# Gated-delta triangular inverse: odd chunks moved to the opposite half of the PE array, with paired PSUM banks for the level products

A Trainium2 kernel in raw Bass, reviewed for correctness before it was run.

## The reference

~~~python
import math, functools
import jax, jax.numpy as jnp
from jax import lax
import numpy as np
D_MODEL = 1024
BATCH = 1
SEQ = 512
DEPTH = 2
DEC_BATCH = 8
DEC_SEQ = 8
PAST_LEN = 256
PAGE_SIZE = 128
N_A = DEPTH // 2
N_B = DEPTH - N_A
D_FF = ((8 * D_MODEL // 3 + 127) // 128) * 128
P_DIM = 256
H_A = 8
DK = 128
DV = 128
QKV_DIM = H_A * (2 * DK + DV)
PROJ_A = QKV_DIM + H_A * DV + 2 * H_A
CONV_W = 4
CHUNK = 64
H_B = 16
HD_B = D_MODEL // H_B
Q_BLOCK = 128
SB_BIAS_INIT = -8.0
EPS = 1e-6
kernel_name = "yoco_gdn_stickbreaking_macaron_step"
def _rms_norm(x, g):
    xf = x.astype(jnp.float32)
    y = xf * lax.rsqrt(jnp.mean(xf * xf, axis=-1, keepdims=True) + EPS)
    return (y * g.astype(jnp.float32)).astype(x.dtype)
def _l2norm(x):
    return x * lax.rsqrt(jnp.sum(x * x, axis=-1, keepdims=True) + EPS)
def _swiglu(h, w_in, w_out):
    gu = h @ w_in
    gate, up = gu[..., :D_FF], gu[..., D_FF:]
    return (jax.nn.silu(gate) * up) @ w_out
def _gated_delta_chunked(q, k, v, g, beta, s0):
    f32 = jnp.float32
    bsz, t_len, h, dk = q.shape
    dv = v.shape[-1]
    c = min(CHUNK, t_len)
    pad = (-t_len) % c
    q = _l2norm(q.astype(f32)) * (dk ** -0.5)
    k = _l2norm(k.astype(f32))
    v = v.astype(f32)
    g = g.astype(f32)
    beta = beta.astype(f32)
    if pad:
        pw = ((0, 0), (0, pad), (0, 0), (0, 0))
        q, k, v = jnp.pad(q, pw), jnp.pad(k, pw), jnp.pad(v, pw)
        g, beta = jnp.pad(g, pw[:3]), jnp.pad(beta, pw[:3])
    n = (t_len + pad) // c
    def blk(t):
        return jnp.moveaxis(t.reshape((bsz, n, c, h) + t.shape[3:]), 3, 1)
    q, k, v, g, beta = blk(q), blk(k), blk(v), blk(g), blk(beta)
    gc = jnp.cumsum(g, axis=-1)
    incl = jnp.tril(jnp.ones((c, c), dtype=bool))
    strict = jnp.tril(jnp.ones((c, c), dtype=bool), -1)
    diff = gc[..., :, None] - gc[..., None, :]
    decay = jnp.where(incl, jnp.exp(jnp.where(incl, diff, 0.0)), 0.0)
    kb = k * beta[..., None]
    m = jnp.where(strict, jnp.einsum('bhnid,bhnjd->bhnij', kb, k) * decay, 0.0)
    eye = jnp.eye(c, dtype=f32)
    rhs = jnp.concatenate([v * beta[..., None], kb * jnp.exp(gc)[..., None]], axis=-1)
    sol = lax.linalg.triangular_solve(eye + m, rhs, left_side=True, lower=True,
                                      unit_diagonal=True)
    u, w = sol[..., :dv], sol[..., dv:]
    qk = jnp.where(incl, jnp.einsum('bhnid,bhnjd->bhnij', q, k) * decay, 0.0)
    q_dec = q * jnp.exp(gc)[..., None]
    k_dec = k * jnp.exp(gc[..., -1:] - gc)[..., None]
    g_tot = jnp.exp(gc[..., -1])
    def step(s, xs):
        u_n, w_n, qk_n, qd_n, kd_n, gt_n = xs
        v_new = u_n - jnp.einsum('bhck,bhkv->bhcv', w_n, s)
        o_n = (jnp.einsum('bhck,bhkv->bhcv', qd_n, s)
               + jnp.einsum('bhcs,bhsv->bhcv', qk_n, v_new))
        s = s * gt_n[..., None, None] + jnp.einsum('bhck,bhcv->bhkv', kd_n, v_new)
        return s, o_n
    xs = tuple(jnp.moveaxis(t, 2, 0) for t in (u, w, qk, q_dec, k_dec, g_tot))
    s_fin, o = lax.scan(step, s0.astype(f32), xs)
    o = jnp.moveaxis(jnp.moveaxis(o, 0, 2), 1, 3).reshape(bsz, n * c, h, dv)[:, :t_len]
    return o, s_fin
def _gdn_mixer(h, conv_prev, s0, w_in, w_conv, a_log, dt_bias, o_norm, w_out):
    bsz, t_len, _ = h.shape
    proj = h @ w_in
    qkv = proj[..., :QKV_DIM]
    gate = proj[..., QKV_DIM:QKV_DIM + H_A * DV]
    a_in = proj[..., QKV_DIM + H_A * DV:QKV_DIM + H_A * DV + H_A]
    b_in = proj[..., QKV_DIM + H_A * DV + H_A:]
    xp = jnp.concatenate([conv_prev.astype(qkv.dtype), qkv], axis=1)
    conv = xp[:, 0:t_len] * w_conv[0]
    for j in range(1, CONV_W):
        conv = conv + xp[:, j:j + t_len] * w_conv[j]
    conv = jax.nn.silu(conv)
    new_conv = xp[:, t_len:]
    q = conv[..., :H_A * DK].reshape(bsz, t_len, H_A, DK)
    k = conv[..., H_A * DK:2 * H_A * DK].reshape(bsz, t_len, H_A, DK)
    v = conv[..., 2 * H_A * DK:].reshape(bsz, t_len, H_A, DV)
    beta = jax.nn.sigmoid(b_in.astype(jnp.float32))
    g = -jnp.exp(a_log.astype(jnp.float32)) * jax.nn.softplus(
        a_in.astype(jnp.float32) + dt_bias.astype(jnp.float32))
    o, s_new = _gated_delta_chunked(q, k, v, g, beta, s0)
    o = _rms_norm(o.astype(h.dtype), o_norm) * jax.nn.silu(gate.reshape(bsz, t_len, H_A, DV))
    return o.reshape(bsz, t_len, H_A * DV) @ w_out, new_conv, s_new.astype(h.dtype)
def _stick_breaking(q, k, v, bias, q_start):
    f32 = jnp.float32
    t_q = q.shape[1]
    qb = min(Q_BLOCK, t_q)
    scale = HD_B ** -0.5
    bias_f = bias.astype(f32)[None, :, None, None]
    outs = []
    for s0 in range(0, t_q, qb):
        s1 = min(s0 + qb, t_q)
        n_keys = q_start + s1
        kb, vb = k[:, :n_keys], v[:, :n_keys]
        z = jnp.einsum('bqhd,bkhd->bhqk', q[:, s0:s1].astype(f32), kb.astype(f32)) * scale + bias_f
        q_pos = q_start + s0 + jnp.arange(s1 - s0)
        k_pos = jnp.arange(n_keys)
        mask = k_pos[None, :] < q_pos[:, None]
        log_keep = jnp.where(mask, jax.nn.log_sigmoid(-z), 0.0)
        after = lax.cumsum(log_keep, axis=3, reverse=True) - log_keep
        att = jnp.where(mask, jnp.exp(jax.nn.log_sigmoid(z) + after), 0.0)
        outs.append(jnp.einsum('bhqk,bkhd->bqhd', att.astype(v.dtype), vb))
    return jnp.concatenate(outs, axis=1)
def _sb_mixer(h, k_all, v_all, q_start, w_q, bias, w_o):
    bsz, t_len, _ = h.shape
    q = (h @ w_q).reshape(bsz, t_len, H_B, HD_B)
    o = _stick_breaking(q, k_all, v_all, bias, q_start)
    return o.reshape(bsz, t_len, H_B * HD_B) @ w_o
def _trunk(x, p, conv0, rec0, k_past, v_past, w):
    bsz, t_len, _ = x.shape
    q_start = 0 if k_past is None else k_past.shape[1]
    convs, recs = [], []
    k_all = v_all = k_new = v_new = None
    for i in range(DEPTH):
        x = x + 0.5 * _swiglu(_rms_norm(x, w['ffn1_norm'][i]), w['ffn1_w_in'][i], w['ffn1_w_out'][i])
        h = _rms_norm(x, w['mix_norm'][i])
        if i < N_A:
            y, c_new, s_new = _gdn_mixer(h, conv0[i], rec0[i], w['a_w_in'][i], w['a_conv'][i],
                                         w['a_A_log'][i], w['a_dt_bias'][i], w['a_o_norm'][i],
                                         w['a_w_out'][i])
            convs.append(c_new)
            recs.append(s_new)
        else:
            y = _sb_mixer(h, k_all, v_all, q_start, w['b_w_q'][i - N_A], w['b_bias'][i - N_A],
                          w['b_w_o'][i - N_A])
        x = x + y
        x = x + 0.5 * _swiglu(_rms_norm(x, w['ffn2_norm'][i]), w['ffn2_w_in'][i], w['ffn2_w_out'][i])
        x = x + (p[i] @ w['ple_w_in'][i]) * jax.nn.sigmoid(
            _rms_norm(x, w['ple_norm'][i]) @ w['ple_w_gate'][i])
        if i == N_A - 1:
            kv = _rms_norm(x, w['kv_norm']) @ w['w_kv']
            k_new = kv[..., :H_B * HD_B].reshape(bsz, t_len, H_B, HD_B)
            v_new = kv[..., H_B * HD_B:].reshape(bsz, t_len, H_B, HD_B)
            if k_past is None:
                k_all, v_all = k_new, v_new
            else:
                k_all = jnp.concatenate([k_past.astype(k_new.dtype), k_new], axis=1)
                v_all = jnp.concatenate([v_past.astype(v_new.dtype), v_new], axis=1)
    y = _rms_norm(x, w['final_norm'])
    return y, jnp.stack(convs), jnp.stack(recs), k_new, v_new
def setup_inputs(seed: int = 0) -> dict:
    key = jax.random.key(seed)
    keys = iter(jax.random.split(key, 48))
    f32 = jnp.float32
    def nrm(shape, scale=1.0):
        return jax.random.normal(next(keys), shape, f32) * scale
    def gain(shape):
        return 1.0 + 0.02 * jax.random.normal(next(keys), shape, f32)
    n_pages = PAST_LEN // PAGE_SIZE
    n_used = DEC_BATCH * n_pages
    n_phys = n_used + max(1, n_used // 4)
    page_table = jax.random.permutation(next(keys), n_phys)[:n_used].reshape(
        DEC_BATCH, n_pages).astype(jnp.int32)
    dt = jax.random.uniform(next(keys), (N_A, H_A), f32, minval=0.001, maxval=0.1)
    return {
        'x_prompt': nrm((BATCH, SEQ, D_MODEL)),
        'x_sample': nrm((DEC_BATCH, DEC_SEQ, D_MODEL)),
        'cache_k': nrm((n_phys, PAGE_SIZE, H_B, HD_B)),
        'cache_v': nrm((n_phys, PAGE_SIZE, H_B, HD_B)),
        'state_conv': nrm((N_A, DEC_BATCH, CONV_W - 1, QKV_DIM)),
        'state_rec': nrm((N_A, DEC_BATCH, H_A, DK, DV), 0.1),
        'page_table': page_table,
        'p_prompt': nrm((DEPTH, BATCH, SEQ, P_DIM)),
        'p_sample': nrm((DEPTH, DEC_BATCH, DEC_SEQ, P_DIM)),
        'ffn1_norm': gain((DEPTH, D_MODEL)),
        'ffn1_w_in': nrm((DEPTH, D_MODEL, 2 * D_FF), D_MODEL ** -0.5),
        'ffn1_w_out': nrm((DEPTH, D_FF, D_MODEL), D_FF ** -0.5),
        'mix_norm': gain((DEPTH, D_MODEL)),
        'ffn2_norm': gain((DEPTH, D_MODEL)),
        'ffn2_w_in': nrm((DEPTH, D_MODEL, 2 * D_FF), D_MODEL ** -0.5),
        'ffn2_w_out': nrm((DEPTH, D_FF, D_MODEL), D_FF ** -0.5),
        'ple_w_in': nrm((DEPTH, P_DIM, D_MODEL), P_DIM ** -0.5),
        'ple_norm': gain((DEPTH, D_MODEL)),
        'ple_w_gate': nrm((DEPTH, D_MODEL, D_MODEL), D_MODEL ** -0.5),
        'a_w_in': nrm((N_A, D_MODEL, PROJ_A), D_MODEL ** -0.5),
        'a_conv': nrm((N_A, CONV_W, QKV_DIM), CONV_W ** -0.5),
        'a_A_log': jnp.log(jax.random.uniform(next(keys), (N_A, H_A), f32, minval=1.0, maxval=16.0)),
        'a_dt_bias': dt + jnp.log(-jnp.expm1(-dt)),
        'a_o_norm': gain((N_A, DV)),
        'a_w_out': nrm((N_A, H_A * DV, D_MODEL), (H_A * DV) ** -0.5),
        'kv_norm': gain((D_MODEL,)),
        'w_kv': nrm((D_MODEL, 2 * H_B * HD_B), D_MODEL ** -0.5),
        'b_w_q': nrm((N_B, D_MODEL, H_B * HD_B), D_MODEL ** -0.5),
        'b_bias': SB_BIAS_INIT + 0.5 * jax.random.normal(next(keys), (N_B, H_B), f32),
        'b_w_o': nrm((N_B, H_B * HD_B, D_MODEL), (H_B * HD_B) ** -0.5),
        'final_norm': gain((D_MODEL,)),
    }
def reference(x_prompt, x_sample, cache_k, cache_v, state_conv, state_rec, page_table,
              p_prompt, p_sample, ffn1_norm, ffn1_w_in, ffn1_w_out, mix_norm, ffn2_norm,
              ffn2_w_in, ffn2_w_out, ple_w_in, ple_norm, ple_w_gate, a_w_in, a_conv, a_A_log,
              a_dt_bias, a_o_norm, a_w_out, kv_norm, w_kv, b_w_q, b_bias, b_w_o, final_norm):
    w = dict(ffn1_norm=ffn1_norm, ffn1_w_in=ffn1_w_in, ffn1_w_out=ffn1_w_out,
             mix_norm=mix_norm, ffn2_norm=ffn2_norm, ffn2_w_in=ffn2_w_in,
             ffn2_w_out=ffn2_w_out, ple_w_in=ple_w_in, ple_norm=ple_norm,
             ple_w_gate=ple_w_gate, a_w_in=a_w_in, a_conv=a_conv, a_A_log=a_A_log,
             a_dt_bias=a_dt_bias, a_o_norm=a_o_norm, a_w_out=a_w_out, kv_norm=kv_norm,
             w_kv=w_kv, b_w_q=b_w_q, b_bias=b_bias, b_w_o=b_w_o, final_norm=final_norm)
    bp = x_prompt.shape[0]
    conv0_p = [jnp.zeros((bp, CONV_W - 1, QKV_DIM), x_prompt.dtype) for _ in range(N_A)]
    rec0_p = [jnp.zeros((bp, H_A, DK, DV), x_prompt.dtype) for _ in range(N_A)]
    y_prompt, conv_prompt, rec_prompt, k_prompt, v_prompt = _trunk(
        x_prompt, p_prompt, conv0_p, rec0_p, None, None, w)
    db, n_pages = page_table.shape
    k_past = cache_k[page_table].reshape(db, n_pages * cache_k.shape[1], H_B, HD_B)
    v_past = cache_v[page_table].reshape(db, n_pages * cache_v.shape[1], H_B, HD_B)
    conv0_s = [state_conv[i] for i in range(N_A)]
    rec0_s = [state_rec[i] for i in range(N_A)]
    y_sample, conv_sample, rec_sample, k_sample, v_sample = _trunk(
        x_sample, p_sample, conv0_s, rec0_s, k_past, v_past, w)
    return (y_prompt, y_sample, conv_prompt, rec_prompt, k_prompt, v_prompt,
            conv_sample, rec_sample, k_sample, v_sample)
_drawn_inputs = setup_inputs
def setup_inputs(seed=0):
    import zlib
    import numpy as np
    out = dict(_drawn_inputs(seed))
    spreads = {}
    factors = {'cache_k': 6.458,
     'cache_v': 5.067,
     'ffn1_norm': 4.573,
     'ffn2_norm': 6.459,
     'ple_norm': 200.0,
     'a_o_norm': 5.499,
     'kv_norm': 7.838,
     'b_w_q': 5.923,
     'b_bias': 8.0,
     'b_w_o': 3.625,
     'final_norm': 21.015}
    for name, (base, spread) in spreads.items():
        noise = np.random.default_rng([zlib.crc32(name.encode()), seed]).standard_normal(out[name].shape)
        drawn = base * np.exp(spread * noise) if base else spread * noise
        out[name] = __import__('jax').numpy.asarray(drawn.astype(out[name].dtype))
    for name, factor in factors.items():
        out[name] = (out[name] * factor).astype(out[name].dtype)
    return out
~~~

## The kernel before

This version passed the check below.

Parts that the change does not touch are left out, as marked.

~~~python
from contextlib import ExitStack
import concourse.bass as bass
from concourse import mybir
F32 = mybir.dt.float32
F32R = mybir.dt.float32r
I32 = mybir.dt.int32
ALU = mybir.AluOpType
ACT = mybir.ActivationFunctionType
ds = bass.ds
P = 128
NEG_BIG = -1.0e30
SOFTPLUS_CAP = 40.0
EPS = 1e-6
SLOT = 2048
class Step:
    def __init__(self, kind, stats=False, after=None, sums=False, fills=(), layer=0, units=0, ka=0, kb=0, loads=None,
                 view=None, rhs=None, into=None, dst=None, scale=1.0, coef=1.0, end=False, first=0, alone=False):
        self.kind = kind
        self.stats = stats
        self.after = after
        self.sums = sums
        self.fills = fills
# ... lines 23 to 30 left out
def program(nc, A, O):
    _, TP, D = A["x_prompt"].shape
    NB, TD, _ = A["x_sample"].shape
    TS = NB * TD
    T = TP + TS
    HC = T // 2
    C0 = 320
    KD = D // P
    FF = A["ffn1_w_in"].shape[2] // 2
    FT = FF // P
    PK = A["p_prompt"].shape[-1] // P
    QKV = A["a_conv"].shape[-1]
    CT = QKV // P
    HA = A["a_A_log"].shape[-1]
    CW = A["a_conv"].shape[1]
    CP = CW - 1
    DH = P
    PROJ = A["a_w_in"].shape[-1]
    HB = A["b_bias"].shape[-1]
    HD = D // HB
    PT = TP // P
    NT = PT + 1
    NPG = A["page_table"].shape[1]
    NPHYS, PGS = A["cache_k"].shape[:2]
    assert (T, HC, KD, HA, CW, PK, NPG, HD, PGS, TS) == (576, 288, 8, 8, 4, 2, 2, 64, 128, 64) and CT == 3 * HA
    XP = CP + TP + NB * (CP + TD)
    XC = XP - CP
    GROUPS = [(0, KD), (KD, KD), (2 * KD, FT - 2 * KD)]
    AB0 = PROJ - P
    RB = 96
    NR = P - RB
    RA = NR - 2 * HA
    ctx = ExitStack()
    with ctx:
# ... lines 65 to 79 left out
        def sem(name):
            return ctx.enter_context(nc.semaphore(name))
# ... lines 82 to 187 left out
        ps = ctx.enter_context(nc.psum_tensor("ps", [P, 8, 512], F32))
        flat = ps[:].rearrange("p b n -> p (b n)")
        PARTS = ((0, C0), (C0, T))
        TILE = tuple(flat[:, 1024 * m + 512 - C0:1024 * m + 512 - C0 + T] for m in range(2))
        STAT = ps[:, 4:6, 0:HC]
        PIN = flat[:, 3 * 1024 + 512 - C0:3 * 1024 + 512 - C0 + T]
        QUARTERS = (slice(0, P // 2), slice(P // 2, P))
        TOP, BOTTOM = QUARTERS
        def halves(ap):
            return ap.rearrange("p (c n) -> p c n", c=2)
        def seqs(ap, n=TD):
            return ap.rearrange("p (b t) -> p b t", t=n)
        raw_in = [sem("raw_in0"), sem("raw_in1")]
# ... lines 201 to 282 left out
        EARLY_FILLS = 7
        SETUP_FILLS = 10
# ... lines 285 to 287 left out
        HX, HID, PR = (hx_hi, hx_lo), (hid_hi, hid_lo), (p_hi, p_lo)
# ... lines 289 to 402 left out
        def split_lo(dve, target, m):
# ... lines 404 to 409 left out
            nc.vector.tensor_tensor(w_lo[:, m, 0:k], s.view(m, slot), w_hi[:, m, 0:k].bitcast(F32),
                                    ALU.subtract).then_inc(w_lo_done, 1)
            if s.kind == "ple":
                dve.wait_ge(pw_hi_done, i * 4 + (KD * s.n["ple"] + 2 * r + m + 1))
                nc.vector.tensor_tensor(pw_lo[:, m], pin_view((s.n["unit"] + r) % 2, m), pw_hi[:, m].bitcast(F32),
                                        ALU.subtract).then_inc(pw_lo_done, 1)
        def load_unit(sp, s, i, r):
            slot, landed = slot_of(s, r)
# ... lines 418 to 505 left out
        LEVELS = 7
        S_LEVELS = 3
# ... lines 508 to 522 left out
        NG = HA // 2
# ... lines 524 to 561 left out
        C_G, C_B = RA, NR + RA + HA
        C_E, C_S = PT * HA, 2 * PT * HA
        squared = [gates[:, HA // 2 + j] for j in range(4)], [sqb[:, 0], sqb[:, 1], ssum[:], std[:]]
        sum_s, std16 = gates[:, HA - 2], gates[:, HA - 1]
        SQUARE_SUMS = ps[:, 6:8, 0:HC]
        r = Region(scratch0, hx1)
        names = ("knT", "kbT", "qnT", "swap0", "dx", "mt", "x", "xt", "vb", "swap1", "kd", "qkm")
        lane = [{n: r.take(f"{n}{a}", [P, PT, P]) for n in names} for a in range(2)]
        for a in range(2):
            lane[a]["vn"] = r.take(f"vn{a}", [P, P])
            lane[a]["wn"], lane[a]["eb"] = lane[a]["x"], lane[a]["mt"]
            for name, of, half in (("mtc", "mt", 0), ("mt_off", "mt", 1), ("xc", "x", 0), ("xtc", "x", 1), ("A", "kbT", 0), ("mo", "dx", 0)):
                lane[a][name] = lane[a][of][:].rearrange("p i c -> p (i c)")[:, half * PT * P // 2:(half + 1) * PT * P // 2] \
                    .rearrange("p (i c) -> p i c", i=PT)
        def qd_of(a, hp):
            return lane[a][f"swap{hp % 2}"]
        def kbg_of(a, hp):
            return lane[a][f"swap{(hp + 1) % 2}"]
        r = Region(split0, split1)
        over_k = Region(r.at, split1)
# ... lines 582 to 603 left out
            osq[h] = r.take(f"osq{h}", [P, T])
        osq[5] = Region(small1, room).take("osq5", [P, T])
        normed = [osq[h] for h in (2, 3, 6, 7)]
        FIRST_SUMS, LAST_SUMS = (0, 1, 4, 5), (2, 3, 6, 7)
        SQUARED = (0, 1, 4, 5, 2, 3, 6, 7)
        o_sums = osq[5]
        O_SUMS = ps[:, 2:6:3, 0:HC]
        S_BANK = (6, 7)
        READ_BANK, ROWS_BANK, OUT_BANK = (6, 6, 6, 2), (7, 7, 7, 5), (6, 6, 6, 2)
        SW = NB * 2 * TD + (NB - 1) * 2 * TD
        def st(h):
            return qkv[:, HA + 2 * h:HA + 2 * h + 2, 0:TP].rearrange("p c (b d) -> p c b d", d=DH)
        def st1(h, b):
            return qkv[:, HA + 2 * h + b // PT, (b % PT) * DH:(b % PT + 1) * DH]
        def bank(n, k=1):
            return ps[:, n] if k == 1 else ps[:, n:n + k].rearrange("p b n -> p (b n)")
        def quarters_of(ap):
            return ap[:, 0:PT * P // 2].rearrange("p (i c) -> p i c", i=PT)
        def lane_bank(a, j):
            return bank(3 * a + j)
        def by_head(ap):
            return ap.rearrange("p (h t) -> p h t", h=HA)
        def cnt(hp, a, per_head, n):
            return hp * (2 * per_head) + (2 * n + a + 1)
        def of_group(t, q):
            return t[:, q:HA:NG]
        def sample_state(q, h):
            return 2 * q + h // NG
        gdn_step = [t for t in plan if t.kind == "gdn"][0]
        new_rows_step = [t for t in plan if t.kind == "newrows"][0]
        AB_ROWS = slice(RB, P)
        def square(act, c):
            b, j = c // 4, c % 4
            act.wait_ge(conv_done, 2 * c + 2)
            if b >= 2:
                act.wait_ge(g["summed"], b - 1)
            nc.scalar.activation(squared[b % 2][j], qkv[:, c], ACT.Square).then_inc(g["square"], 1)
        def softplus_exp(act):
            R = AB_ROWS
# ... lines 643 to 700 left out
        def log_decays(dve):
            R = AB_ROWS
# ... lines 703 to 869 left out
        def gdn_pool(pool, s):
            def mask(hp, a, level):
                L = lane[a]
# ... lines 873 to 875 left out
                elif level == 1:
                    pool.wait_ge(g["xtu"], cnt(hp, a, LEVELS, 0))
                    pool.wait_ge(g["xtr"], hp * 2 + (a + 1))
                    if hp == 0:
                        done(f"zero{a}", nc.gpsimd.memset(L["xt"][:, :, TOP], 0.0))
                else:
                    pool.wait_ge(g["am"], cnt(hp, a, LEVELS - 1, level - 2))
                nc.gpsimd.tensor_tensor(L["mo"], L["mtc"], lm[:, level].unsqueeze(1).to_broadcast((P, PT, P // 2)),
                                        ALU.mult).then_inc(g["mo"], 1)
            def decay_states(q, h):
                pool.wait_ge(sample_states_in[q], 64)
# ... lines 887 to 895 left out
            def gated(h):
                pool.wait_ge(g["osq"], SQUARED.index(h) + 1)
                nc.gpsimd.tensor_tensor(qkv[:, h], qkv[:, h], gates[:, h], ALU.mult).then_inc(g["og"], 1)
            pool.wait_ge(g["summed"], 4)
# ... lines 900 to 902 left out
            for hp in range(NG):
# ... lines 904 to 922 left out
                if hp + 1 < NG:
                    queries_decayed(hp + 1)
            pool.wait_ge(g["dtm"], HA * (LEVELS - 1))
            nc.gpsimd.memset(inv[:].bitcast(F32), 0.0).then_inc(g["og"], 1)
            pool.wait_ge(g["su"], HA * PT)
# ... lines 928 to 930 left out
        def gdn_act(act, s):
# ... lines 932 to 943 left out
            def sample_level(level, b):
                after(act, f"am{level}_s")
                done(f"acp{level}_s", nc.scalar.activation(A_s[0:TS], by_head(bank(S_BANK[b])[0:TS]), ACT.Copy))
            def sample_solved():
                after(act, "wm_s")
# ... lines 949 to 952 left out
            def decays(hp):
                for a in range(2):
                    act.wait_ge(g["bcg"], hp * 2 + (a + 1))
                    nc.scalar.activation(lane[a]["eb"][:], bank(S_BANK[a]), ACT.Exp).then_inc(g["eb"], 1)
            def decay_matrix(hp, a):
                L, h = lane[a], 2 * hp + a
                after(act, "ncst")
                act.wait_ge(g["masked"], h + 1)
# ... lines 961 to 966 left out
            def rows_by_token(hp):
                def scaled(dst, j, c):
                    for i in range(PT):
                        last = nc.scalar.activation(dst[:, i], lane_bank(0, j)[:, i * P:(i + 1) * P], ACT.Copy, scale=c(i))
                    return last
                after(act, "be0", "exk0")
                act.wait_ge(g["kt"], hp * 2 + 1)
                scaled(kbg_of(0, hp), 2, lambda i: bec[:, i * HA + 2 * hp:i * HA + 2 * hp + 1])
                scaled(lane[0]["kd"], 2, lambda i: kdc[:, i * HA + 2 * hp:i * HA + 2 * hp + 1]).then_inc(g["by_scalar"], 1)
                act.wait_ge(g["vt"], hp * 2 + 1)
                scaled(lane[0]["vb"], 0, lambda i: tokc[:, i, C_B + 2 * hp:C_B + 2 * hp + 1]).then_inc(g["by_scalar"], 1)
            decays(0)
            decay_matrix(0, 0)
            decay_matrix(0, 1)
            for hp in range(NG):
                rows_by_token(hp)
                if hp == 1:
                    sample_level(1, 1)
                for level in range(1, LEVELS):
                    for a in range(2):
                        act.wait_ge(g["am"], cnt(hp, a, LEVELS - 1, level - 1))
                        Q = BOTTOM if level == LEVELS - 1 else slice(0, P)
                        nc.scalar.activation(lane[a]["A"][Q], quarters_of(lane_bank(a, 1))[Q], ACT.Copy).then_inc(g["acp"], 1)
                    if hp == NG - 1 and level <= 4:
                        if level == 1:
                            act.wait_ge(g["ocp"], PT * (HA - 2))
                            after(act, "osum1_s")
                        o_square(FIRST_SUMS[level - 1])
                    if (hp, level) == (0, 2):
                        sample_decay()
                        sample_decay_matrix()
                    if (hp, level) == (0, 6):
                        sample_first_inverse()
                    if (hp, level) == (1, 2):
                        sample_level(2, 0)
                    if (hp, level) == (1, 4):
                        sample_solved()
                for a in range(2):
                    act.wait_ge(g["wm"], hp * 2 + (a + 1))
                    nc.scalar.activation(lane[a]["wn"][:], lane_bank(a, 2), ACT.Copy, scale=-1.0).then_inc(g["wn"], 1)
                for i in range(PT):
                    for a in range(2):
                        act.wait_ge(g["vm"], cnt(hp, a, PT, i))
                        nc.scalar.activation(lane[a]["vn"][:], lane_bank(a, 0)[:, 0:P], ACT.Copy).then_inc(g["vcp"], 1)
                    last_step = hp + 1 < NG and i == PT - 1
                    if last_step:
                        decay_matrix(hp + 1, 0)
                    for a in range(2):
                        act.wait_ge(g["su"], cnt(hp, a, PT, i))
                        nc.scalar.activation(qkv[:, 2 * hp + a, i * P:(i + 1) * P], lane_bank(a, 1)[:, 0:P], ACT.Copy
                                             ).then_inc(g["ocp"], 1)
                    if (hp, i) == (NG - 1, 0):
                        act.wait_ge(g["dtm"], HA * (LEVELS - 1))
                        after(act, "osum2_s")
                        o_square(2)
# ... lines 1022 to 1030 left out
            done("osums", nc.scalar.activation(halves(o_sums[:]), O_SUMS, ACT.Copy))
            next_step = plan[plan.index(s) + 1]
            after(act, "su7_s")
            split_hi(act, (next_step, 0, 0), 0)
# ... lines 1035 to 1047 left out
        def gdn_dve(dve, s):
# ... lines 1049 to 1056 left out
            S = slice(0, TS)
# ... lines 1058 to 1114 left out
            def sample_level2():
                after(dve, "dtm2_s")
                done("xtu2_s", tt(xt_s[S], xt_s[S], by_head(bank_b[S]), ALU.subtract))
            def sample_read(q):
                after(dve, f"sw{q}_s", "utc_s")
# ... lines 1120 to 1143 left out
            def queries(hp):
                for a in range(2):
                    h = 2 * hp + a
                    dve.wait_ge(g["bcq"], h + 1)
                    stt(cols(lane[a]["qnT"][:]), qkv[:, h, 0:TP], DH ** -0.5, bank(S_BANK[a]), ALU.mult, ALU.mult).then_inc(g["qn"], 1)
            def keys_normed(hp):
                for a in range(2):
                    h = 2 * hp + a
                    dve.wait_ge(g["bck"], h + 1)
                    tt(cols(lane[a]["knT"][:]), qkv[:, h + HA, 0:TP], lane_bank(a, 2), ALU.mult).then_inc(g["kn"], 1)
            def keys_weighted(hp):
                for a in range(2):
                    L, h = lane[a], 2 * hp + a
                    dve.wait_ge(g["kn"], h + 1)
                    dve.wait_ge(g["bcb"], h + 1)
                    tt(cols(L["kbT"][:]), cols(L["knT"][:]), lane_bank(a, 2), ALU.mult).then_inc(g["kb"], 1)
            sample_spread()
            queries(0)
            keys_normed(0)
            keys_weighted(0)
            for hp in range(NG):
                for a in range(2):
                    L, n = lane[a], hp * 2 + (a + 1)
                    dve.wait_ge(g["kk"], n)
                    dve.wait_ge(g["dexp"], n)
                    dve.wait_ge(g["qd"], n)
                    kk = t4(bank(S_BANK[a]))
                    tt(L["mtc"][TOP], kk[TOP, :, TOP], L["dx"][TOP, :, TOP], ALU.mult)
                    tt(L["mtc"][BOTTOM], kk[BOTTOM, :, BOTTOM], L["dx"][BOTTOM, :, BOTTOM], ALU.mult)
                    tt(L["mt_off"][TOP], kk[TOP, :, BOTTOM], L["dx"][TOP, :, BOTTOM], ALU.mult).then_inc(g["mt"], 1)
                    dve.wait_ge(g["qk"], n)
                    tt(L["qkm"][:], t4(lane_bank(a, 1)), L["dx"][:], ALU.mult).then_inc(g["qkm"], 1)
                for a in range(2):
                    L = lane[a]
                    dve.wait_ge(g["mo"], cnt(hp, a, LEVELS - 1, 0))
                    one = ident_c[:].unsqueeze(1).to_broadcast((P, PT, P // 2))
                    tt(L["xtc"], one, L["mo"], ALU.subtract).then_inc(g["xtu"], 1)
                    dve.wait_ge(g["xtr"], hp * 2 + (a + 1))
                    tt(L["xc"], one, quarters_of(lane_bank(a, 1)), ALU.subtract).then_inc(g["xc"], 1)
                L, h = lane[1], hp * 2 + 1
                dve.wait_ge(g["kt"], h + 1)
                tt(kbg_of(1, hp)[:], t4(lane_bank(1, 2)), col(bec[:, 0:C_E], h), ALU.mult)
                tt(L["kd"][:], t4(lane_bank(1, 2)), col(kdc[:, 0:C_E], h), ALU.mult).then_inc(g["by_vector"], 1)
                dve.wait_ge(g["vt"], h + 1)
                tt(L["vb"][:], t4(lane_bank(1, 0)), tokc[:, 0:PT, C_B + h:C_B + h + 1].to_broadcast((P, PT, P)),
                   ALU.mult).then_inc(g["by_vector"], 1)
                for level in range(1, LEVELS):
                    for a in range(2):
                        L = lane[a]
                        dm, dtm = quarters_of(lane_bank(a, 2)), quarters_of(lane_bank(a, 0))
                        if level < LEVELS - 1:
                            Q = TOP if level == LEVELS - 2 else slice(0, P)
                            dve.wait_ge(g["dm"], cnt(hp, a, LEVELS - 2, level - 1))
                            tt(L["xc"][Q], L["xc"][Q], dm[Q], ALU.subtract).then_inc(g["xu"], 1)
                        dve.wait_ge(g["dtm"], cnt(hp, a, LEVELS - 1, level - 1))
                        if level < LEVELS - 2:
                            tt(L["xtc"], L["xtc"], dtm, ALU.subtract).then_inc(g["xtu"], 1)
                        elif level == LEVELS - 2:
                            tt(L["xt"][TOP, :, TOP], L["xtc"][TOP], dtm[TOP], ALU.subtract)
                            tt(L["xt"][BOTTOM, :, BOTTOM], L["xtc"][BOTTOM], dtm[BOTTOM], ALU.subtract).then_inc(g["xtu"], 1)
                        else:
                            nc.vector.tensor_scalar(L["xt"][TOP, :, BOTTOM], dtm[TOP], -1.0, None, ALU.mult).then_inc(g["xtu"], 1)
                    if (hp, level) == (0, 1):
                        sample_normed()
                    if (hp, level) == (0, 2):
                        sample_decayed()
                    if (hp, level) == (0, 3):
                        sample_masked()
                    if (hp, level) == (0, 4):
                        sample_values()
                    if (hp, level) == (0, 5):
                        sample_keys()
                        sample_level0()
                    if (hp, level) == (1, 1):
                        sample_level1()
                    if (hp, level) == (1, 3):
                        sample_level2()
                    if (hp, level) == (1, 5):
# ... lines 1222 to 1257 left out
                for i in range(PT):
                    for a in range(2):
# ... lines 1260 to 1262 left out
                        if i == 0:
                            nc.vector.tensor_copy(state[:, a], lane_bank(a, 1)[:, P:2 * P]).then_inc(g["su"], 1)
                        else:
                            stt(state[:, a], state[:, a], est[:, C_E + i * HA + 2 * hp + a:C_E + i * HA + 2 * hp + a + 1],
                                lane_bank(a, 1)[:, P:2 * P], ALU.mult, ALU.add).then_inc(g["su"], 1)
                    if early and i == 0:
                        keys_normed(hp + 1)
# ... lines 1270 to 1280 left out
                    if (hp, i) == (3, 3):
                        sample_update(3)
                        sample_update(7)
            next_step = plan[plan.index(s) + 1]
            after(dve, "ostd0", "ostd1")
            done("orec0", nc.vector.reciprocal(rs_c[:, 0:PT * HA], std_c[:, 0:PT * HA]))
            done("orec1", nc.vector.reciprocal(rs_c[0:TS, PT * HA:], std_c[0:TS, PT * HA:]))
            split_lo(dve, (next_step, 0, 0), 0)
            after(dve, "ihi0", "ihi1")
            done("ilo0", tt(inv[32:64, 0:P], bank(5)[0:32, 0:P], inv[0:32, 0:P].bitcast(F32), ALU.subtract))
            done("ilo1", tt(inv[32:32 + HA, P:], bank(5)[0:HA, P:P + TS], inv[0:HA, P:].bitcast(F32), ALU.subtract))
            dve.wait_ge(sample_states_out, 32 * (HA - 1))
            for h in range(HA + 1):
# ... lines 1294 to 1302 left out
                if h:
                    dve.wait_ge(hid_hi_done, s.n["hid"] + h)
                    tt(hid_lo[:, h - 1], normed[(h - 1) % 4][:], hid_hi[:, h - 1].bitcast(F32), ALU.subtract).then_inc(hid_done, 1)
                if h == 4:
                    split_lo(dve, (next_step, 0, 0), 1)
        def norm_bank(h):
            return bank(2 + h % 5)
        def norm_spread(pe, h):
            if h >= 5:
                pe.wait_ge(g["of"], 2 * (h - 5) + 2)
            for i in range(PT):
                pick = e32_r[0:64, HA * i + h:HA * i + h + 1].to_broadcast((64, P))
                last = nc.tensor.matmul(norm_bank(h)[:, i * P:(i + 1) * P], pick, inv[:, 0:P], start=True, stop=True)
            last.then_inc(g["bco"], 1)
        def sample_norm_spread(pe):
            for h in range(HA):
                last = nc.tensor.matmul(bank(7)[:, h * TS:(h + 1) * TS], e32_r[0:64, h:h + 1].to_broadcast((64, P)), inv[:, P:],
                                        start=True, stop=True)
            done("o_sample_scales", last)
        def gdn_pe(pe, s):
            mm, tr = nc.tensor.matmul, nc.tensor.transpose
            def col(a, j, i):
                return lane_bank(a, j)[:, i * P:(i + 1) * P]
            def quarter(a, j, i, Q):
                return lane_bank(a, j)[Q, i * P // 2:(i + 1) * P // 2]
            pe.wait_ge(evac[0], s.n["unit"])
            pe.wait_ge(evac[1], s.n["eb"])
            for par in range(2):
                pe.wait_ge(tok_ev[par], (s.n["tok"] + 1 - par) // 2)
            bank_a, bank_b = bank(S_BANK[0]), bank(S_BANK[1])
            def heads(name, out, lhs, rhs, which=range(HA), w=TS, rows_=TS):
                for x, h in enumerate(which):
                    last = mm(out[0:rows_, x * w:(x + 1) * w], lhs(h), rhs(h), start=True, stop=True)
                done(name, last)
            def turned(name, out, src, which=range(HA), w=TS):
                for x, h in enumerate(which):
                    last = tr(out[0:TS, x * w:(x + 1) * w], src(h), ident[0:src(h).shape[0], 0:src(h).shape[0]])
                done(name, last)
            def spread(out, src, p0, n):
                return mm(out, ones[p0:p0 + n], src[p0:p0 + n].rearrange("p h t -> p (h t)"), start=True, stop=True)
            def sample_norms():
                after(pe, "mq_s", "mk_s", "mg_s", "mb_s")
                spread(bank_a, dx_s, 0, 2 * HA)
                done("bcqk_s", spread(bank_b, mt_s, 0, 2 * HA))
# ... lines 1347 to 1363 left out
            def sample_am(level, out):
                after(pe, f"mo{level}_s", "xc_s" if level == 1 else f"xu{level - 1}_s")
                heads(f"am{level}_s", out, lambda h: mo_s[0:TS, h], lambda h: x_s[0:TS, h])
            def sample_dm(level):
                after(pe, f"acp{level}_s", f"xtu{level - 1}_s" if level > 1 else "xt0_s")
                if level < S_LEVELS - 1:
                    heads(f"dm{level}_s", bank_a, lambda h: xt_s[0:TS, h], lambda h: A_s[0:TS, h])
                heads(f"dtm{level}_s", bank_b, lambda h: A_s[0:TS, h], lambda h: xt_s[0:TS, h])
            def sample_solve():
                after(pe, f"xtu{S_LEVELS - 1}_s")
                heads("wm_s", bank_a, lambda h: kbg_s[:, h], lambda h: xt_s[0:TS, h], rows_=P)
                heads("ut_s", bank_b, lambda h: vb_s[:, h], lambda h: xt_s[0:TS, h], rows_=P)
# ... lines 1376 to 1397 left out
            def sample_update(q, h):
# ... lines 1399 to 1403 left out
                for half in range(2):
                    R = slice(half * TS // 2, (half + 1) * TS // 2)
# ... lines 1406 to 1416 left out
            def spread_rows(out, p0, c, stop=True):
                R = slice(p0 // 64 * 64, p0 // 64 * 64 + 64)
# ... lines 1419 to 1422 left out
            def spread_keys(hp):
                for a in range(2):
                    if hp:
                        pe.wait_ge(g["wn"], 2 * (hp - 1) + a + 1)
                    spread_rows(lane_bank(a, 2), 0, HA + 2 * hp + a).then_inc(g["bck"], 1)
            def spread_decays(hp):
                for a in range(2):
# ... lines 1430 to 1436 left out
            def spread_betas(hp):
                for a in range(2):
                    pe.wait_ge(g["kn"], 2 * hp + a + 1)
                    spread_rows(lane_bank(a, 2), 64, 2 * hp + a).then_inc(g["bcb"], 1)
            def keys_read(hp, a):
                pe.wait_ge(g[("by_scalar", "by_vector")[a]], hp * 2 + 1)
            def values_read(hp, a):
                pe.wait_ge(g[("by_scalar", "by_vector")[a]], hp * 2 + 2)
            def first_factor(hp, a):
                pe.wait_ge(g["mo"], cnt(hp, a, LEVELS - 1, 0))
                pe.wait_ge(g["qkm"], hp * 2 + (a + 1))
                for i in range(PT):
                    for Q in QUARTERS:
                        last = mm(quarter(a, 1, i, Q), lane[a]["mo"][Q, i], ident[Q, Q], start=True, stop=True)
                last.then_inc(g["xtr"], 1)
            spread_queries(0)
# ... lines 1453 to 1456 left out
            for hp in range(NG):
                for a in range(2):
                    L, n = lane[a], hp * 2 + (a + 1)
                    pe.wait_ge(g["dexp"], n)
                    pe.wait_ge(g["kb"], n)
# ... lines 1462 to 1469 left out
                for a in range(2):
                    for i in range(PT):
                        last = tr(col(a, 2, i), lane[a]["knT"][:, i], ident[:])
                    last.then_inc(g["kt"], 1)
                first_factor(hp, 0)
# ... lines 1475 to 1477 left out
                    last.then_inc(g["vt"], 1)
                first_factor(hp, 1)
                pe.wait_ge(g["mt"], hp * 2 + 2)
                if hp == 0:
                    sample_norms()
                if hp == 1:
                    sample_am(1, bank_b)
                if hp == 2:
                    sample_output(0)
                if hp == 3:
                    sample_update(1, 1)
                for level in range(1, LEVELS):
                    for a in range(2):
                        L = lane[a]
                        if level < LEVELS - 1:
                            pe.wait_ge(g["mo"], cnt(hp, a, LEVELS - 1, level))
                        if level == 1:
                            pe.wait_ge(g["xc"], hp * 2 + (a + 1))
                        else:
                            pe.wait_ge(g["xu"], cnt(hp, a, LEVELS - 2, level - 2))
                        for i in range(PT):
                            if level == LEVELS - 1:
                                last = mm(quarter(a, 1, i, BOTTOM), L["mt_off"][TOP, i], L["xc"][TOP, i], start=True, stop=True)
                                continue
                            for Q in QUARTERS:
                                last = mm(quarter(a, 1, i, Q), L["mo"][Q, i], L["xc"][Q, i], start=True, stop=True)
                        last.then_inc(g["am"], 1)
                    if (hp, level) == (0, 2):
                        sample_decays()
                    if (hp, level) == (0, 3):
                        sample_products()
                    if (hp, level) == (0, 4):
                        sample_values()
                    if (hp, level) == (0, 5):
                        sample_keys()
                    if (hp, level) == (0, 6):
                        sample_first_inverse()
                    if (hp, level) == (1, 1):
                        sample_dm(1)
                    if (hp, level) == (1, 2):
                        sample_am(2, bank_a)
                    if (hp, level) == (1, 3):
                        sample_dm(2)
                    if (hp, level) == (1, 4):
# ... lines 1522 to 1541 left out
                        sample_new_rows(2)
                    if (hp, level) == (3, 5):
                        sample_output(2)
                    if (hp, level) == (3, 6):
                        sample_update(2, 2)
                    for a in range(2):
                        L = lane[a]
                        pe.wait_ge(g["acp"], cnt(hp, a, LEVELS - 1, level - 1))
                        pe.wait_ge(g["xtu"], cnt(hp, a, LEVELS, level - 1))
                        if level == 1:
                            values_read(hp, a)
                        if level == LEVELS - 1:
                            for i in range(PT):
                                last = mm(quarter(a, 0, i, TOP), L["A"][BOTTOM, i], L["xt"][BOTTOM, i, BOTTOM], start=True, stop=True)
                            last.then_inc(g["dtm"], 1)
                            continue
                        for i in range(PT):
                            for Q in QUARTERS[0:1 + (level < LEVELS - 2)]:
                                last = mm(quarter(a, 2, i, Q), L["xtc"][Q, i], L["A"][Q, i], start=True, stop=True)
                        last.then_inc(g["dm"], 1)
                        for i in range(PT):
                            for Q in QUARTERS:
                                last = mm(quarter(a, 0, i, Q), L["A"][Q, i], L["xtc"][Q, i], start=True, stop=True)
                        last.then_inc(g["dtm"], 1)
                for a in range(2):
                    L = lane[a]
                    pe.wait_ge(g["xtu"], cnt(hp, a, LEVELS, LEVELS - 1))
                    after(pe, f"zero{a}")
                    for i in range(PT):
                        last = mm(col(a, 2, i), kbg_of(a, hp)[:, i], L["xt"][:, i], start=True, stop=True)
                    last.then_inc(g["wm"], 1)
                early = hp + 1 < NG
                if early:
                    after(pe, ("xc_s", "vnc0_s", "osum1_s")[hp])
                    spread_queries(hp + 1)
                for i in range(PT):
                    for a in range(2):
                        L = lane[a]
                        if i:
                            pe.wait_ge(g["vcp"], cnt(hp, a, PT, i - 1))
                            pe.wait_ge(g["su"], cnt(hp, a, PT, i - 1))
                        last = mm(col(a, 0, 0), L["xt"][:, i], L["vb"][:, i], start=True, stop=i == 0)
                        if i == 1:
                            pe.wait_ge(g["wn"], hp * 2 + (a + 1))
# ... lines 1586 to 1588 left out
                    for a in range(2):
                        L = lane[a]
# ... lines 1591 to 1634 left out
        NP = HB // 2
        HS = 2 * TS
        PGC = HB * TD
        ZW = 5 * 512
# ... lines 1639 to 1647 left out
        NQ = NP * NB * 2 * TD
# ... lines 1649 to 1684 left out
        O_BANK, K_BANK, PAGE_BANK = 5, 6, 7
        page_banks = [PAGE_BANK] * (NB - 1) + [4]
        BANK_A, BANK_B, BANK_C = (0, 1024), (512, 1536), 2048
        QC = TP // 2
# ... lines 1689 to 1723 left out
        def attend_pool(pool, s):
# ... lines 1725 to 1732 left out
            def low_parts(n, banks, g):
                for first in banks:
# ... lines 1735 to 1738 left out
                    nc.gpsimd.tensor_tensor(bank_of(ls_lo[:, n % 2], first), bank_of(ls[:, n % 2], first),
                                            bank_of(ls_hi[:, n % 2], first).bitcast(F32), ALU.subtract).then_inc(at["lo"], 1)
            for m in range(2):
                pool.wait_ge(evac[m], s.n["unit"] if m == 0 else s.n["eb"])
# ... lines 1743 to 1877 left out
        def attend_dve(dve, s):
# ... lines 1879 to 1909 left out
            def page_sums(n):
# ... lines 1911 to 1920 left out
                dve.wait_ge(at["att_tr"], n)
                tt(att_page[n][:], page_z(n), r_page[n][:], ALU.subtract).then_inc(at["sub_page"], 1)
            def page_keys(n):
                dve.wait_ge(at["att_tr"], n + 1)
# ... lines 1925 to 1955 left out
            for n in range(NP - 1):
# ... lines 1957 to 1981 left out
                dve.wait_ge(hid_hi_done, s.n["hid"] + n + 1)
                tt(hid_lo[:, n, 0:TP], ps[:, O_BANK], hid_hi[:, n, 0:TP].bitcast(F32), ALU.subtract).then_inc(hid_done, 1)
                if n:
                    page_output(n - 1)
# ... lines 1986 to 2002 left out
            dve.wait_ge(hid_hi_done, s.n["hid"] + NP)
            tt(hid_lo[:, NP - 1, 0:TP], ps[:, O_BANK], hid_hi[:, NP - 1, 0:TP].bitcast(F32), ALU.subtract).then_inc(hid_done, 1)
            page_output(NP - 2)
            page_keys(NP - 1)
# ... lines 2007 to 2275 left out
        HALF_D = D // 2
# ... lines 2277 to 2498 left out
        def _(act):
# ... lines 2500 to 2504 left out
            for s in plan:
                def body(i, r, split):
                    N = unit_no(s, i, r)
# ... lines 2508 to 2627 left out
        def _(dve):
# ... lines 2629 to 2631 left out
            for s in plan:
                def body(i, r, split):
                    N = unit_no(s, i, r)
# ... lines 2635 to 2639 left out
                    if s.kind == "gu":
# ... lines 2641 to 2656 left out
                        nc.vector.tensor_tensor(hid_lo[:, ds(u, 1)], hid_f[:].unsqueeze(1), hid_hi[:, ds(u, 1)].bitcast(F32),
                                                ALU.subtract).then_inc(hid_done, 1)
                        move_rows(dve, s, 0, fills_at(s, u, 1))
                    elif s.kind == "upd":
# ... lines 2661 to 2756 left out
                elif s.kind == "p":
# ... lines 2758 to 2766 left out
                    for k in range(PK):
                        dve.wait_ge(p_hi_done, PK * s.layer + k + 1)
                        nc.vector.tensor_tensor(p_lo[:, k], p_f[s.layer][:, k], p_hi[:, k].bitcast(F32), ALU.subtract).then_inc(p_done, 1)
                elif s.kind == "gdn":
                    gdn_dve(dve, s)
# ... lines 2772 to 2865 left out
_OUTS = ["y_prompt", "y_sample", "conv_prompt", "rec_prompt", "k_prompt", "v_prompt",
         "conv_sample", "rec_sample", "k_sample", "v_sample"]
def kernel(**inputs):
# ... lines 2869 to 2874 left out
    for name, value in inputs.items():
        a = _np.ascontiguousarray(value)
        arrays[f"in_{name}"] = a
        ins[name] = nc.dram_tensor(f"in_{name}", a.shape, _mybir.dt.from_np(a.dtype), kind="ExternalInput").ap()
# ... lines 2879 to 2887 left out
    outs = {n: nc.dram_tensor(f"out_{n}", tuple(shapes[n]), F32, kind="ExternalOutput").ap() for n in _OUTS}
# ... lines 2889 to 2892 left out
~~~

## The change

Each inverse level before the last multiplies 64x64 diagonal blocks for four chunks per head. The change sends odd chunks' products to the opposite partition half and to a second PSUM bank, so that neighbouring small matmuls use all four 64x64 quarters of the PE array. `A` and `xtc` hold odd chunks with their halves exchanged, while `xc` and `mo` keep the old layout. The exchange is undone when the compact transposed inverse is spread into `xt`. ScalarE and VectorE read both banks in one instruction through `pairs_of`.

~~~diff
--- before.py
+++ after.py
@@ -618,8 +618,12 @@
         def bank(n, k=1):
             return ps[:, n] if k == 1 else ps[:, n:n + k].rearrange("p b n -> p (b n)")
         def quarters_of(ap):
             return ap[:, 0:PT * P // 2].rearrange("p (i c) -> p i c", i=PT)
+        def pairs_of(a):
+            return ps[:, 3 * a + 1:3 * a + 3, 0:PT * P // 4].rearrange("p e (x c) -> p x e c", x=PT // 2)
+        def by_pair(ap):
+            return ap.rearrange("p (x e) c -> p x e c", e=2)
         def lane_bank(a, j):
             return bank(3 * a + j)
         def by_head(ap):
             return ap.rearrange("p (h t) -> p h t", h=HA)
@@ -984,10 +988,12 @@
                     sample_level(1, 1)
                 for level in range(1, LEVELS):
                     for a in range(2):
                         act.wait_ge(g["am"], cnt(hp, a, LEVELS - 1, level - 1))
-                        Q = BOTTOM if level == LEVELS - 1 else slice(0, P)
-                        nc.scalar.activation(lane[a]["A"][Q], quarters_of(lane_bank(a, 1))[Q], ACT.Copy).then_inc(g["acp"], 1)
+                        if level == LEVELS - 1:
+                            nc.scalar.activation(lane[a]["A"][BOTTOM], quarters_of(lane_bank(a, 1))[BOTTOM], ACT.Copy).then_inc(g["acp"], 1)
+                        else:
+                            nc.scalar.activation(by_pair(lane[a]["A"]), pairs_of(a), ACT.Copy).then_inc(g["acp"], 1)
                     if hp == NG - 1 and level <= 4:
                         if level == 1:
                             act.wait_ge(g["ocp"], PT * (HA - 2))
                             after(act, "osum1_s")
@@ -1176,9 +1182,12 @@
                 for a in range(2):
                     L = lane[a]
                     dve.wait_ge(g["mo"], cnt(hp, a, LEVELS - 1, 0))
                     one = ident_c[:].unsqueeze(1).to_broadcast((P, PT, P // 2))
-                    tt(L["xtc"], one, L["mo"], ALU.subtract).then_inc(g["xtu"], 1)
+                    half = one[:, 0:PT // 2]
+                    tt(L["xtc"][:, 0::2], half, L["mo"][:, 0::2], ALU.subtract)
+                    tt(L["xtc"][BOTTOM, 1::2], half[TOP], L["mo"][TOP, 1::2], ALU.subtract)
+                    tt(L["xtc"][TOP, 1::2], half[BOTTOM], L["mo"][BOTTOM, 1::2], ALU.subtract).then_inc(g["xtu"], 1)
                     dve.wait_ge(g["xtr"], hp * 2 + (a + 1))
                     tt(L["xc"], one, quarters_of(lane_bank(a, 1)), ALU.subtract).then_inc(g["xc"], 1)
                 L, h = lane[1], hp * 2 + 1
                 dve.wait_ge(g["kt"], h + 1)
@@ -1189,19 +1198,23 @@
                    ALU.mult).then_inc(g["by_vector"], 1)
                 for level in range(1, LEVELS):
                     for a in range(2):
                         L = lane[a]
-                        dm, dtm = quarters_of(lane_bank(a, 2)), quarters_of(lane_bank(a, 0))
+                        dm, dtm = pairs_of(a), quarters_of(lane_bank(a, 0))
                         if level < LEVELS - 1:
                             Q = TOP if level == LEVELS - 2 else slice(0, P)
                             dve.wait_ge(g["dm"], cnt(hp, a, LEVELS - 2, level - 1))
-                            tt(L["xc"][Q], L["xc"][Q], dm[Q], ALU.subtract).then_inc(g["xu"], 1)
+                            xc = by_pair(L["xc"])[Q]
+                            tt(xc, xc, dm[Q], ALU.subtract).then_inc(g["xu"], 1)
                         dve.wait_ge(g["dtm"], cnt(hp, a, LEVELS - 1, level - 1))
                         if level < LEVELS - 2:
                             tt(L["xtc"], L["xtc"], dtm, ALU.subtract).then_inc(g["xtu"], 1)
                         elif level == LEVELS - 2:
-                            tt(L["xt"][TOP, :, TOP], L["xtc"][TOP], dtm[TOP], ALU.subtract)
-                            tt(L["xt"][BOTTOM, :, BOTTOM], L["xtc"][BOTTOM], dtm[BOTTOM], ALU.subtract).then_inc(g["xtu"], 1)
+                            for Q in (BOTTOM, TOP):
+                                S = QUARTERS[1 - QUARTERS.index(Q)]
+                                tt(L["xt"][Q, 0::2, Q], L["xtc"][Q, 0::2], dtm[Q, 0::2], ALU.subtract)
+                                last = tt(L["xt"][Q, 1::2, Q], L["xtc"][S, 1::2], dtm[S, 1::2], ALU.subtract)
+                            last.then_inc(g["xtu"], 1)
                         else:
                             nc.vector.tensor_scalar(L["xt"][TOP, :, BOTTOM], dtm[TOP], -1.0, None, ALU.mult).then_inc(g["xtu"], 1)
                     if (hp, level) == (0, 1):
                         sample_normed()
@@ -1324,8 +1337,12 @@
             def col(a, j, i):
                 return lane_bank(a, j)[:, i * P:(i + 1) * P]
             def quarter(a, j, i, Q):
                 return lane_bank(a, j)[Q, i * P // 2:(i + 1) * P // 2]
+            def paired(a, i, Q):
+                return lane_bank(a, 1 + i % 2)[Q, i // 2 * P // 2:(i // 2 + 1) * P // 2]
+            def across(i, Q):
+                return QUARTERS[1 - QUARTERS.index(Q)] if i % 2 else Q
             pe.wait_ge(evac[0], s.n["unit"])
             pe.wait_ge(evac[1], s.n["eb"])
             for par in range(2):
                 pe.wait_ge(tok_ev[par], (s.n["tok"] + 1 - par) // 2)
@@ -1492,16 +1509,17 @@
                         if level < LEVELS - 1:
                             pe.wait_ge(g["mo"], cnt(hp, a, LEVELS - 1, level))
                         if level == 1:
                             pe.wait_ge(g["xc"], hp * 2 + (a + 1))
+                            keys_read(hp, a)
                         else:
                             pe.wait_ge(g["xu"], cnt(hp, a, LEVELS - 2, level - 2))
                         for i in range(PT):
                             if level == LEVELS - 1:
                                 last = mm(quarter(a, 1, i, BOTTOM), L["mt_off"][TOP, i], L["xc"][TOP, i], start=True, stop=True)
                                 continue
                             for Q in QUARTERS:
-                                last = mm(quarter(a, 1, i, Q), L["mo"][Q, i], L["xc"][Q, i], start=True, stop=True)
+                                last = mm(paired(a, i, across(i, Q)), L["mo"][Q, i], L["xc"][Q, i], start=True, stop=True)
                         last.then_inc(g["am"], 1)
                     if (hp, level) == (0, 2):
                         sample_decays()
                     if (hp, level) == (0, 3):
@@ -1556,9 +1574,10 @@
                             last.then_inc(g["dtm"], 1)
                             continue
                         for i in range(PT):
                             for Q in QUARTERS[0:1 + (level < LEVELS - 2)]:
-                                last = mm(quarter(a, 2, i, Q), L["xtc"][Q, i], L["A"][Q, i], start=True, stop=True)
+                                S = across(i, Q)
+                                last = mm(paired(a, i, Q), L["xtc"][S, i], L["A"][S, i], start=True, stop=True)
                         last.then_inc(g["dm"], 1)
                         for i in range(PT):
                             for Q in QUARTERS:
                                 last = mm(quarter(a, 0, i, Q), L["A"][Q, i], L["xtc"][Q, i], start=True, stop=True)
~~~

## The check

The check is the build for the chip, then a run in the instruction-level simulator with its race detector on. The run must end, and the outputs must be finite and agree with the reference within bounds. The ways it can end:

A. it passes
B. a data race: two accesses to the same memory (SBUF, PSUM or DRAM) that nothing orders, a PSUM bank conflict among them
C. a semaphore race: a wait that different increments can meet, or an increment or clear that is not ordered with a wait and can change what the wait sees
D. deadlock or hang: instructions wait on each other for ever, whether the build finds the cycle, the simulator stops, or the run times out
E. NaN or inf turns up in an output or on the way
F. wrong values: finite, but they differ from the reference by more than the check allows
G. a read of memory that was never written or still holds another tile's data, or an access out of bounds
H. the build refuses the kernel: no space, an operand or instruction that the hardware rules do not allow, or a check of the builder such as low-precision accumulation
I. the chip stops the program with an error

## The review, before the run

**Layout of the prompt lanes.** `paired(a, i, Q)` selects bank `3a+1+i%2`, columns `(i//2)*64`. `pairs_of` with `i = 2x+e` reads the same place.
- For odd i, `am` puts block Q in the other half, so `A` is exchanged. The three new `xtc` writes exchange it in the same way.
- `dm` contracts `xtc[S]` with `A[S]` and writes half Q, so `xc` stays straight.
- `dtm` writes block S into half Q, which is where exchanged `xtc` holds it. The in-place subtract therefore agrees.
- At level 5 the odd writes take `xtc[S, 1::2]` into `xt[Q, 1::2, Q]`, which is straight again. Level 6 uses straight operands, and its `am` uses bank 1 only. Safe.

**PSUM reuse.**
- `dm` now overwrites the banks holding `am`. PE waits `acp` for that level first, and `acp` covers both banks.
- The next `am` overwrites `dm` and waits `xu` of the previous level.
- At level 1, `am` newly writes bank `3a+2`, which holds the transposed keys. The added `keys_read(hp, a)` waits for kbg and kd to be read.
- No cycle arises. ScalarE's `rows_by_token` and VectorE's `by_vector` work need `kt`, which PE issues earlier, and not `am`.
- Every matmul is `start=True, stop=True`, so no accumulation is lost. The Trainium skill (PSUM) warns about different row tiles meeting in one bank and quadrant. Here each bank half is written by one row tile per product.

**Counts.** `xtu`, `xu`, `acp`, `am`, `dm` and `dtm` still get one increment per lane and level. Unsignalled writes precede the signalled one on the same engine, as the `mtc` writes already do.

**Operands.** Patterns have at most three free dimensions. Partition-shifted VectorE output already exists in `inv[32:64, ...]` from `bank(5)[0:32, ...]`. The two SBUF inputs of each new `xtc` subtract start in the same half. An input half different from the output half already exists for PE at level 6.

**Least trusted place: the name `S` in `gdn_dve`.** The function sets `S = slice(0, TS)`, that is rows 0:64, and its nested sample helpers close over it. For example, `sample_level2` does `tt(xt_s[S], xt_s[S], by_head(bank_b[S]), ALU.subtract)`.

The new level-5 loop runs in the body of `gdn_dve` itself and assigns `S = QUARTERS[1 - QUARTERS.index(Q)]` for Q = BOTTOM, then TOP. It ends with S = BOTTOM, rows 64:128. Python closures read the variable when called, so every helper called later sees rows 64:128.

The first rebinding is at (hp, level) = (0, 5), just before `sample_keys()` and `sample_level0()` in the same trip. `sample_level1` at (1, 1) and `sample_level2` at (1, 3) follow. `sample_normed` through `sample_values` ran earlier and are sound.

PE still reads `xt_s[0:TS, h]` and `x_s[0:TS, h]`, so the sample inverse loses its updates, or reads rows this phase did not write. The semaphores still fire, so nothing hangs. The same PE waits bracket the VectorE accesses, so a race is unlikely.

What the shifted rows contain decides the symptom. Sample tokens occupy only 64 rows. The code respects this elsewhere, as in `rs_c[0:TS, PT * HA:]`. `bec[:, 0:C_E]` shows that `bec` has further columns, evidently for the sample. If `sample_keys` scales by `bec[S, ...]` and `kdc[S, ...]`, it reads rows 64:128 that were never written, which the simulator fills with NaN. NaN then passes through `kbg_s`, `wm_s` and the new values into `rec_sample` and `y_sample`. If those rows hold stale weights instead, the sample outputs are finite and wrong. The helper bodies are left out, so this remains uncertain. A 64-partition tensor indexed by S would fail at build.

In `gdn_pe`, `S = across(i, Q)` is also new, but no visible helper there uses S.

Chances: A 2%, B 5%, C 1%, D 1%, E 39%, F 32%, G 13%, H 6%, I 1%.

Forecast: E

## The result

The version read memory that it had not written, or went out of bounds.

~~~text
RuntimeError: Attempt to read data for sbuf tensor bec_132 (id: 89) accessed memory that's uninitialized
~~~

## The repair

A later version passed the same check. Against the failing version:

~~~diff
--- before.py
+++ after.py
@@ -1204,21 +1204,21 @@
                             Q = TOP if level == LEVELS - 2 else slice(0, P)
                             dve.wait_ge(g["dm"], cnt(hp, a, LEVELS - 2, level - 1))
                             xc = by_pair(L["xc"])[Q]
                             tt(xc, xc, dm[Q], ALU.subtract).then_inc(g["xu"], 1)
                         dve.wait_ge(g["dtm"], cnt(hp, a, LEVELS - 1, level - 1))
                         if level < LEVELS - 2:
                             tt(L["xtc"], L["xtc"], dtm, ALU.subtract).then_inc(g["xtu"], 1)
                         elif level == LEVELS - 2:
                             for Q in (BOTTOM, TOP):
-                                S = QUARTERS[1 - QUARTERS.index(Q)]
+                                other = QUARTERS[1 - QUARTERS.index(Q)]
                                 tt(L["xt"][Q, 0::2, Q], L["xtc"][Q, 0::2], dtm[Q, 0::2], ALU.subtract)
-                                last = tt(L["xt"][Q, 1::2, Q], L["xtc"][S, 1::2], dtm[S, 1::2], ALU.subtract)
+                                last = tt(L["xt"][Q, 1::2, Q], L["xtc"][other, 1::2], dtm[other, 1::2], ALU.subtract)
                             last.then_inc(g["xtu"], 1)
                         else:
                             nc.vector.tensor_scalar(L["xt"][TOP, :, BOTTOM], dtm[TOP], -1.0, None, ALU.mult).then_inc(g["xtu"], 1)
                     if (hp, level) == (0, 1):
                         sample_normed()
                     if (hp, level) == (0, 2):
                         sample_decayed()
                     if (hp, level) == (0, 3):
                         sample_masked()
~~~

## Why

**The fault.** `gdn_dve` opens with `S = slice(0, TS)`, rows 0:64, because the sample batch has 64 tokens. Its nested helpers use that name without taking it as an argument. One printed body shows this: `tt(xt_s[S], xt_s[S], by_head(bank_b[S]), ALU.subtract)`.

The change adds another assignment to the name, directly in the body of `gdn_dve`: `S = QUARTERS[1 - QUARTERS.index(Q)]`. A nested function looks up an enclosing variable when it is called, so this assignment changes what every later helper call sees.

**Order of events.** With `LEVELS = 7`, the branch `level == LEVELS - 2` is level 5.
- The loop `for Q in (BOTTOM, TOP)` gives S = TOP, then S = BOTTOM. Both lanes end with S = BOTTOM, rows 64:128.
- The first such trip is (hp, level) = (0, 5). After the lane loop, the same trip calls `sample_keys()` and `sample_level0()`.
- `sample_normed`, `sample_decayed`, `sample_masked` and `sample_values` run at levels 1 to 4 of that hp, before the rebinding.

The tool names `bec_132`. The prompt lanes read `bec` as `bec[:, 0:C_E]` and by single columns below `C_E`. The change touches neither read, and the version before passed with both. A read of `bec` that goes wrong only now therefore points to a sample helper. `sample_keys` is the natural candidate, since in the prompt lanes `bec` scales the key rows. If it takes the sample columns of `bec` at rows `S`, it now asks for rows 64:128, where there are no sample tokens. That would be the read at which the simulator stopped.

**The repair.** It renames the loop's variable to `other` in its assignment and in the one subtract that uses it. Both uses select the same half as before, so the prompt arithmetic does not change. `S` stays `slice(0, TS)` for all helpers. This cures the fault: the sample work returns to its own rows, rather than the stray rows being filled to quiet the checker.

Nothing else differs, and the repaired version passes. So the paired banks, the exchanged halves, the added `keys_read(hp, a)` and the `xtc` writes had nothing to do with the failure. Neither did `S = across(i, Q)` in `gdn_pe`, which stays as it was.

**Not settled.** The body of `sample_keys` is left out, and the message gives neither an instruction nor rows. That this helper made the read, and that the rows were 64:128, is inferred from the call order and the rename. What the outputs would have been without the stop is not run.

## On a chip

It would very likely do harm: the helpers that use `S` and are called from (0, 5) on would work on rows 64:128, while TensorE still reads `xt_s[0:TS, h]` and `x_s[0:TS, h]`, so the sample outputs would come from missing updates and whatever bytes lay there. This rests on the code. No chip run is shown, and nothing printed shows that the chip would raise an error; most helper bodies are left out.

## The review in hindsight

The review named the cause and chose another letter. It found that the new loop "ends with S = BOTTOM, rows 64:128", placed the first rebinding at (0, 5) just before `sample_keys()`, and named `bec` at rows that were never written.

The step that went wrong is the next one: it said the rows hold what "the simulator fills with NaN" and that "NaN then passes through `kbg_s`, `wm_s`" into the outputs. It assumed that the read itself would be let through. The run stopped at the read of `bec`, before any NaN from it could travel. The question is which failure comes first, and the review's own path begins with a read of unwritten memory. That is G, which it gave 13%.

Its clearance of the prompt-lane layout, the bank reuse and the counts agrees with the repair, which changes nothing in them but one variable's name at level 5, and passes.

## What to carry to other kernels

When a change assigns a short name inside a long Python builder function, search the enclosing function for that name and for nested helpers that read it. A helper sees the value at the time of the call, so list the calls that come after the new assignment. Where such a slip moves an access to rows that nothing wrote, consider that the simulator may stop at the read, as it did at a read of `bec` here, before NaN reaches an output.
